# A change to a kernel

A Trainium2 kernel in Tile. Each change is traced through the code before it is run; then its result is given, and at the end why.

## The inputs

From the reference program:

~~~python
D_MODEL = 1024
BATCH = 1
SEQ = 1024
DEPTH = 2
N_A = DEPTH // 2
N_B = DEPTH - N_A
CHUNK = 128
D_GATE = D_MODEL
N_GROUPS = 8
GROUP_DIM = D_GATE // N_GROUPS
N_HEADS = 8
HEAD_DIM = 64
V_DIM = 2 * HEAD_DIM
QK_WIDTH = N_HEADS * 2 * HEAD_DIM
V_WIDTH = N_HEADS * V_DIM
Q_BLOCK = 128
D_FF = int(math.ceil(8 * D_MODEL / 3 / 256) * 256)
EPS = 1e-6
kernel_name = "yoco_gmlp_diffattn_alibi_swiglu"
_drawn_inputs = setup_inputs
def setup_inputs(seed: int = 0) -> dict:
    key = jax.random.key(seed)
    ks = jax.random.split(key, 20)
    f32 = jnp.float32
    def w(k, shape, fan_in):
        return jax.random.normal(k, shape, f32) * (fan_in ** -0.5)
    def gain(k, shape):
        return 1.0 + 0.05 * jax.random.normal(k, shape, f32)
    return {
        "x": jax.random.normal(ks[0], (BATCH, SEQ, D_MODEL), f32),
        "a_norm": gain(ks[1], (N_A, D_MODEL)),
        "a_w_in": w(ks[2], (N_A, D_MODEL, 2 * D_GATE), D_MODEL),
        "a_v_norm": gain(ks[3], (N_A, D_GATE)),
        "a_w_sp": w(ks[4], (N_A, N_GROUPS, CHUNK, CHUNK), CHUNK),
        "a_b_sp": 1.0 + 0.1 * jax.random.normal(ks[5], (N_A, N_GROUPS, CHUNK), f32),
        "a_w_out": w(ks[6], (N_A, D_GATE, D_MODEL), D_GATE),
        "ffn_norm": gain(ks[7], (DEPTH, D_MODEL)),
        "ffn_w_gu": w(ks[8], (DEPTH, D_MODEL, 2 * D_FF), D_MODEL),
        "ffn_w_down": w(ks[9], (DEPTH, D_FF, D_MODEL), D_FF),
        "kv_norm": gain(ks[10], (D_MODEL,)),
        "kv_w": w(ks[11], (D_MODEL, QK_WIDTH + V_WIDTH), D_MODEL),
        "b_norm": gain(ks[12], (N_B, D_MODEL)),
        "b_w_q": w(ks[13], (N_B, D_MODEL, QK_WIDTH), D_MODEL),
        "b_lambda": 0.1 * jax.random.normal(ks[14], (N_B, 4, HEAD_DIM), f32),
        "b_subln": gain(ks[15], (N_B, V_DIM)),
        "b_w_o": w(ks[16], (N_B, V_WIDTH, D_MODEL), V_WIDTH),
        "final_norm": gain(ks[17], (D_MODEL,)),
    }
def setup_inputs(seed=0):
    import zlib
    import numpy as np
    out = dict(_drawn_inputs(seed))
    spreads = {}
    factors = {'b_norm': 2.912}
    for name, (base, spread) in spreads.items():
        noise = np.random.default_rng([zlib.crc32(name.encode()), seed]).standard_normal(out[name].shape)
        drawn = base * np.exp(spread * noise) if base else spread * noise
        out[name] = __import__('jax').numpy.asarray(drawn.astype(out[name].dtype))
    for name, factor in factors.items():
        out[name] = (out[name] * factor).astype(out[name].dtype)
    return out
~~~

## The kernel

This version passes the check below. Parts that the changes do not touch are left out, as marked.

~~~python
import math
from contextlib import ExitStack, contextmanager
import concourse.bass as bass
import concourse.tile as tile
from concourse import mybir
from concourse.masks import make_identity
from concourse._compat import with_exitstack
F32 = mybir.dt.float32
F32R = mybir.dt.float32r
BF16 = mybir.dt.bfloat16
AF = mybir.ActivationFunctionType
ALU = mybir.AluOpType
PSUM = bass.MemoryType.PSUM
P = 128
D = 1024
S = 1024
KD = D // P
# ... lines 18 to 20 left out
H = 8
EPS = 1e-6
BIG = 3.0e38
# ... lines 24 to 26 left out
class Tensor:
# ... lines 28 to 33 left out
    def _keep(self, i):
        if self.kept is not None:
# ... lines 36 to 38 left out
    def note(store, name, i):
        store.setdefault(name, []).append(i.ins)
    @contextmanager
    def keep(self, store, name):
        before = self.kept
        if name:
            self.kept = store.setdefault(name, [])
        yield
        self.kept = before
    def order(self, store, names):
        line = [i for n in names for i in store[n]]
        info = mybir.DependencyInfo(mybir.DependencyClass.NoSync, mybir.DependencyReason.DATA)
        for a, b in zip(line, line[1:]):
            self.tc.add_manual_dep(b, a.name, info, reason="order of issue")
@with_exitstack
def trunk(ctx, tc, out, x, a_norm, w_z, w_u, gv, w_spT, b_sp, w_out, ffn_norm, w_gu, w_down,
          kv_norm, w_k, w_v, b_norm, w_q, b_lambda, b_subln, w_o, final_norm):
    nc = tc.nc
    V, A, G = nc.vector, nc.scalar, nc.gpsimd
    T = Tensor(tc, nc.tensor)
    def pool(stack, name, bufs=1, **kw):
        return stack.enter_context(tc.tile_pool(name=name, bufs=bufs, reuse_waits="tile", **kw))
    def right(stack, name, bufs=1):
        return pool(stack, name, bufs, side="right")
    const = ctx.enter_context(tc.tile_pool(name="const", bufs=1))
    right(ctx, "even").tile([P, 8], F32, name="even")
# ... lines 65 to 75 left out
    A.activation(junk[:, :1], mhalf, AF.Gelu_apprx_tanh)
# ... lines 77 to 84 left out
    def new_x(src=None):
        ts = [xs.tile([P, D], F32, name="x", tag="xs") for _ in range(NT)]
        ts = ts[4:] + ts[:4]
        for t in range(NT):
            if src is not None:
                nc.sync.dma_start(out=ts[t], in_=src[t])
        return ts
    def rstd_of(ss, scale, name):
        m = sm.tile([P, 1], F32, name=name + "_m", tag="s_m")
        V.tensor_scalar(m, ss, scale, EPS, ALU.mult, ALU.add)
# ... lines 95 to 99 left out
    class Norm:
        def __init__(self, c, acc, sq):
            self.c, self.n, self.acc, self.sq, self.parts = c, c.stop - c.start, acc, sq, []
        def add(self, x, last=False):
            part = self.acc if not self.parts else self.sq()
            A.activation(part, x[:, self.c], AF.Square)
# ... lines 106 to 109 left out
        def finish(self, col, row, name=None):
            nt = self.n // P
            with T.keep(line, name and name + ("col",)):
                for j in range(nt):
                    for i, p in enumerate(self.parts):
# ... lines 115 to 117 left out
            if name:
                T.note(line, name + ("mean",), i)
            r = sm.tile([P, 4], F32, name="nr4")
            marks["pow"] = G.tensor_tensor(r[:, :nt], m[:, :nt], mhalf.broadcast_to([P, nt]), op=ALU.pow).ins
            with T.keep(line, name and name + ("row",)):
                for j in range(nt):
                    T.transpose(row[:, j * P:j * P + P], r[:, j:j + 1].broadcast_to([P, P]), ident)
            return r
    def scale(x, c, row, gain=None):
        n = c.stop - c.start
        if gain is None:
            return V.tensor_tensor(x[:, c], x[:, c], row[:, :n], op=ALU.mult)
        return V.scalar_tensor_tensor(x[:, c], x[:, c], gain, row[:, :n], ALU.mult, ALU.mult)
    def split(hi, lo, src):
        A.copy(hi, src)
        return V.tensor_tensor(lo, src, hi.bitcast(F32), op=ALU.subtract)
    def new_hT(*pools):
        hi, lo = [], []
        for h in range(2):
            hp = pools[h % len(pools)]
            hi.append(hp.tile([P, KD, 512], F32R, name="hT_hi", tag="hT"))
            lo.append(hp.tile([P, KD, 512], F32R, name="hT_lo", tag="hT"))
        return hi, lo
    class Pieces:
        def __init__(self, raw_pool, raw_tag, w_pools, pattern):
            self.raw, self.raw_tag, self.w, self.pattern, self.n = raw_pool, raw_tag, w_pools, pattern, 0
        def __call__(self, ap, gain=None, raw=None, parts=1):
            if raw is None:
                raw = self.raw.tile([P, 1024], F32, name="raw", tag=self.raw_tag)
            for c in (slice(0, 512), slice(512, 1024)) if parts == 2 and gain is None else (slice(0, 1024),):
# ... lines 148 to 150 left out
            hi = p.tile([P, 1024], F32R, name="w_hi")
            lo = p.tile([P, 1024], F32R, name="w_lo")
            if gain is None:
                for i in range(parts):
                    c = slice(i * 1024 // parts, (i + 1) * 1024 // parts)
                    split(hi[:, c], lo[:, c], raw[:, c])
            elif gain.shape[1] == 2:
                for k in range(2):
                    c = slice(k * 512, k * 512 + 512)
                    A.activation(hi[:, c], raw[:, c], AF.Copy, scale=gain[:, k:k + 1])
                    i = V.scalar_tensor_tensor(lo[:, c], raw[:, c], gain[:, k:k + 1], hi[:, c].bitcast(F32), ALU.mult, ALU.subtract)
                    T.note(line, ("vlo", self.n), i)
            else:
                v = raw.rearrange("p (k c) -> p k c", c=P)
                G.tensor_tensor(v, v, gain.unsqueeze(2).broadcast_to([P, KD, P]), op=ALU.mult)
                for i in range(parts):
                    c = slice(i * 1024 // parts, (i + 1) * 1024 // parts)
                    split(hi[:, c], lo[:, c], raw[:, c])
            return hi, lo
    def mm3(ps, terms, name=None):
        n = len(terms)
        for i, ((ah, al), (bh, bl)) in enumerate(terms):
# ... lines 173 to 176 left out
    line = {}
    def proj_rows(mmp, hT, get_piece, ncb, post, name, skip=0):
        hi, lo = hT
        for cb in range(ncb):
            ws = [get_piece(cb, kp) for kp in range(4)]
            for t in range(0 if cb else skip, NT):
                h, c = t // 4, slice((t % 4) * P, (t % 4) * P + P)
                ps = mmp.tile([P, 512], F32, name="mm")
                terms = []
                for k in range(KD):
                    wh, wl = ws[k // 2]
                    cs = slice((k % 2) * 512, (k % 2) * 512 + 512)
                    terms.append(((hi[h][:, k, c], lo[h][:, k, c]), (wh[:, cs], wl[:, cs])))
                mm3(ps, terms, (name, cb, t))
                post(cb, t, ps)
    x_v = x.rearrange("(k p) s -> k p s", p=P)
    out_v = out.rearrange("(k p) s -> k p s", p=P)
    fgains = []
    xscr = [tc.dram_tile([NT, P, D], F32, name=f"xscr{i}") for i in range(4)]
    ascr = [tc.dram_tile([7, NF // 2, P, 512], F32, name=f"ascr{i}") for i in range(2)]
    vscr = tc.dram_tile([H, P, NT, 2 * P], F32R, name="vscr")
    oscr = tc.dram_tile([2, P, H, S], F32R, name="oscr")
    def ffn_up(entry, layer, ascr):
        with ExitStack() as st:
            xt = entry.xt
# ... lines 202 to 208 stand in the diff
            for n in ("B11", "B21", "T1", "T2", "B22", "T3", "T4"):
# ... lines 210 to 231 stand in the diff
                    names.insert(i, ("sum", 1, 1, m))
                T.order(line, names)
            else:
                T.order(line, [("outlo", 2, 0), ("sum", 0, 0, 0), ("sum", 0, 0, 1), ("outlo", 2, 1), ("sum", 0, 0, 2), ("sum", 0, 0, 3), ("outlo", 2, 2)])
                wl = lambda i: ("outlo", 6, i)
                sc = lambda k: ("scale", 0, 0, k)
                sm_ = lambda m: ("sum", 0, 1, m)
                b = lambda n, k: ("lo", 0, n, k)
# ... lines 240 to 253 stand in the diff
                A.copy(near, src)
                A.copy(w[:, 0], src)
                T.note(line, name, V.tensor_tensor(w[:, 1], near, w[:, 0].bitcast(F32), op=ALU.subtract))
                return w
            def multiply(ps, w, b, start, name):
                for k in range(4):
                    with T.keep(line, name + (k,)):
                        T.matmul(ps, w[:, 0, k], hi[b][:, k], start=start and k == 0, stop=False, skip_group_check=not start)
                        T.matmul(ps, w[:, 0, k], lo[b][:, k], start=False, stop=False, skip_group_check=not start)
                        T.matmul(ps, w[:, 1, k], hi[b][:, k], start=False, stop=k == 3, skip_group_check=not start)
            def snap(name, src, bufs=1):
                r = op.tile([P, 512], F32, name=name, bufs=bufs)
                A.copy(r, src)
                return r
            def sums(j, gu):
                raw = (raw1 if n_raw[0] % 2 else raw0).tile([P, 2, 2, 4, P], F32, name="graw")
                n_raw[0] += 1
                nc.sync.dma_start(out=raw.rearrange("p a b k c -> p (a b k c)"), in_=w_gu[layer, j, gu])
                a11, a12, a21, a22 = raw[:, 0, 0], raw[:, 0, 1], raw[:, 1, 0], raw[:, 1, 1]
                s4, s3, s2, s1 = (sp.tile([P, 4, P], F32, name=n) for n in ("S4", "S3", "S2", "S1"))
                T.note(line, ("S1", layer, j, gu), G.tensor_tensor(s1, a21, a22, op=ALU.add))
                T.note(line, ("S2", layer, j, gu), G.tensor_tensor(s2, s1, a11, op=ALU.subtract))
                T.note(line, ("S3", layer, j, gu), G.tensor_tensor(s3, a11, a21, op=ALU.subtract))
                return a11, a12, a22, s1, s2, s3, s4
            def sum4(j, gu, a12, s2, s4):
                T.note(line, ("S4", layer, j, gu), G.tensor_tensor(s4, a12, s2, op=ALU.subtract))
            def store(j, g, u, place=None):
                (G if j else V).tensor_tensor(g, g, u, op=ALU.mult)
                if place is not None:
                    nc.sync.dma_start(out=ascr[place, j], in_=g)
            def store_sums(j, a11, a12, a21, a22, room):
                s1, s2, s3, s4 = room
                for to, x, y, op_, place in ((s1, a12, a22, ALU.add, 1), (s2, s1, a11, ALU.subtract, 2), (s3, a11, a12, ALU.subtract, 4),
                                             (s4, a21, s2, ALU.subtract, 3)):
                    G.tensor_tensor(to, x, y, op=op_)
                    nc.sync.dma_start(out=ascr[place, j], in_=to)
            def unit(gu, res):
# ... lines 291 to 296 stand in the diff
                yield
# ... lines 298 to 315 stand in the diff
            SUMS = {}
            def finer(n):
                src = [xt[k + (4 if n == "B21" else 0)][:, h0] for k in range(4)]
                halves = lambda t: t.rearrange("p (k c) -> p k c", k=2)
                names = iter(("c211", "c121", "c210", "c211"))
                f, o = {}, {}
                def room(i):
                    f[i] = halves(xt[i][:, h1] if n == "B21" else op.tile([P, 512], F32, name=next(names)))
                def total(i, x, y):
                    for k in range(2):
                        T.note(line, ("f", layer, n), G.tensor_tensor(f[i][:, k], x(k), y(k), op=ALU.subtract))
                def parts(i):
                    t = xs.tile([P, 2, 2, 256], F32R, name="fine", tag="xs")
                    split(t[:, 0], t[:, 1], f[i])
                    o[i] = t[:, 0], t[:, 1]
                q0, q1 = slice(0, 256), slice(256, 512)
                for i in range(3):
                    room(i)
                total(0, lambda k: src[k][:, q1], lambda k: src[k][:, q0])
                total(2, lambda k: src[k + 2][:, q1], lambda k: src[k][:, q1])
                total(1, lambda k: src[k + 2][:, q1], lambda k: f[0][:, k])
                if n == "T4":
                    parts(0)
                room(3)
                total(3, lambda k: src[k + 2][:, q0], lambda k: f[1][:, k])
                for i in range(n == "T4", 4):
                    parts(i)
                q = lambda k, c: (hi[n][:, k, c], lo[n][:, k, c])
                SUMS[n] = {1: q(slice(0, 2), q0), 2: q(slice(2, 4), q0), 3: q(slice(2, 4), q1), 5: o[0], 6: o[1], 7: o[2], 4: o[3]}
            class Finer:
                def __init__(self, j, n, ag, au, ends):
# ... lines 347 to 349 left out
                    a11, a12, a21, a22 = (t[:, i:i + 2] for t in (ag, au) for i in (0, 2))
                    self.s1 = ps["s1"].tile([P, 2, P], F32, name="s1")
                    G.tensor_tensor(self.s1, a21, a22, op=ALU.add)
                    w = weight(ag, ("w", layer, j, n, 1))
                    self.w = {1: w[:, :, 0:2], 2: w[:, :, 2:4]}
                    G.tensor_tensor(a21, a11, a21, op=ALU.subtract)
                    G.tensor_tensor(a11, self.s1, a11, op=ALU.subtract)
                    G.tensor_tensor(a12, a12, a11, op=ALU.subtract)
                def weights(self, i):
                    if i == 5:
                        self.w[5] = weight(self.s1, ("w", layer, self.j, self.n, 5))
# ... lines 361 to 363 left out
                def mul(self, i):
                    ps, start = self.ps[i], i == 1 or i == 2 and self.n == "B21"
# ... lines 366 to 372 left out
            def pair(j):
                c0, c1 = slice(0, 256), slice(256, 512)
                A_ = [sums(j, gu) for gu in range(2)]
                Z, X = ([mmp[i].tile([P, 512], F32, name="mm") for _ in range(n)] for i, n in ((0, 1), (2, 2)))
                W = mmp[0].tile([P, 2, 256], F32, name="mm")
                Z.append(mmp[0].tile([P, 512], F32, name="mm"))
                def product(ps, src, b, gu, start):
                    multiply(ps, weight(src, ("w", layer, j, gu, b)), b, start, (layer, j, gu, b))
# ... lines 381 to 383 left out
                product(X[0], a11g, "B11", 0, True)
                c11g = snap("c110", X[0], 2)
                product(Z[0], s1g, "T1", 0, True)
                c22g = snap("c220", Z[0])
                sum4(j, 0, a12g, s2g, s4g)
                product(X[0], s2g, "T2", 0, False)
                c12g = snap("c120", X[0])
                product(X[1], a11u, "B11", 1, True)
                c11u = snap("c111", X[1])
                product(X[0], s3g, "T3", 0, False)
                add(c22g, X[0])
                product(Z[0], s4g, "B22", 0, False)
                add(c12g, Z[0])
                product(Z[1], s1u, "T1", 1, True)
                c22u = snap("c221", Z[1])
                sum4(j, 1, a12u, s2u, s4u)
                if j == 1:
                    finer("B21")
                    finer("T4")
                fa = Finer(j, "B21", a12g, a12u, (W[:, 0], W[:, 1]))
                add(c11g[:, c0], fa.mul(1))
                add(c11g[:, c0], fa.mul(2))
                fb = Finer(j, "T4", a22g, a22u, (X[0][:, c0], X[1][:, c0]))
                x = fb.mul(1)
                fb.mul(2)
                c21g = snap("c210", X[0])
                add(c21g[:, c0], x)
                product(X[1], s2u, "T2", 1, False)
                c12u = snap("c121", X[1])
                c21u = op.tile([P, 512], F32, name="c211")
                if j == 1:
                    names = [("d", layer, "T4", 3), ("f", layer, "B21")] + [(s, layer, 1, 0) for s in ("S1", "S2", "S3")]
                    T.order(line, names + [("S1", layer, 1, 1), ("S4", layer, 1, 0), ("f", layer, "T4")])
                for f, cg, cu in ((fa, c11g, c11u), (fb, c21g, c21u)):
                    f.weights(5)
                    z = f.mul(5)
                    if f is fa:
                        add(cu[:, c1], z)
                    else:
                        A.copy(cu[:, c1], z)
# ... lines 424 to 427 left out
                for c in (c11g, c21g, c22g, c12g):
                    A.activation(c, c, AF.Silu)
                product(X[1], s3u, "T3", 1, False)
                add(c22u, X[1])
                for f, cg, cu in ((fa, c11g, c11u), (fb, c21g, c21u)):
                    f.weights(7)
                    x = f.mul(7)
                    if f is fa:
                        both = cu.rearrange("p (i c) -> p i c", i=2)
                        V.tensor_tensor(both, both, x.unsqueeze(1).broadcast_to([P, 2, 256]), op=ALU.add)
                    else:
                        A.copy(cu[:, c0], x)
                        add(cu[:, c1], x)
                    x = f.mul(4)
                    if f is fa:
                        add(cu[:, c0], x)
                add(c21u, X[1])
                store(j, c11g, c11u, 0)
                store(j, c22g, c22u, 6)
                store(j, c21g, c21u, 5)
                product(Z[1], s4u, "B22", 1, False)
                add(c12u, Z[1])
                store(j, c12g, c12u)
                store_sums(j, c11g, c12g, c21g, c22g, (c22u, c12u, c11u, c21u))
# ... lines 452 to 458 stand in the diff
                    names += [(layer, 0, gu, b, k) for k in range(4)]
# ... lines 460 to 485 stand in the diff
            for c in (c11, c22, c12):
                A.activation(c, c, AF.Silu)
            c21 = op.tile([P, 512], F32, name="c210")
            A.activation(c21, X, AF.Silu)
            store(0, c11, d11, 0)
            store(0, c22, d22, 6)
            store(0, c12, d12)
            store(0, c21, X1, 5)
            d21 = op.tile([P, 512], F32, name="c211")
            store_sums(0, c11, c12, c21, c22, (d22, d12, d11, d21))
            for j in range(1, NF // 2):
                pair(j)
    class Steps:
        def __init__(self, half, *parts):
            self.at, self.tiles = [], []
            for pool, name, n in parts:
                t = pool.tile([P, n, 512], F32, name=name, tag=name)
                self.at += [(t, i) for i in range(n)]
            assert len(self.at) == half
        def __getitem__(self, i):
            t, k = self.at[i]
            return t[:, k]
        def load(self, src, cuts):
            i = 0
            for n in cuts:
                t, k = self.at[i]
                assert self.at[i + n - 1] == (t, k + n - 1)
                r = nc.sync.dma_start(out=t[:, k:k + n], in_=src(i, i + n).rearrange("n p c -> p n c"))
                i += n
                yield r
    def ffn_down(layer, ascr, xscr, ending):
        half = NF // 2
        with ExitStack() as st:
            def home(side, name, floats=None, bufs=1):
                p = side(st, f"d{name}{layer}", bufs)
                if floats is not None:
                    p.tile([P, floats], F32, name="pad")
                return p
            if layer:
# ... lines 525 to 527 left out
                w2_p, a0_p = home(pool, "w2"), home(pool, "a0")
                ca_p, cw_p = home(pool, "ca", bufs=3), home(pool, "cw", bufs=3)
                w2b_p, a0b_p = home(pool, "w2b"), home(pool, "a0b")
                a1_p, w4_p = home(right, "a1"), home(right, "w4")
            else:
                w2_p, a0_p, w2b_p, a0b_p = (home(pool, n) for n in ("w2", "a0", "w2b", "a0b"))
# ... lines 534 to 536 left out
                np_, a1_p = home(right, "dn", bufs=2), home(right, "a1")
                home(right, "epad", 2048)
                cw_p, ca_p = home(right, "cw", bufs=3), home(right, "ca", bufs=3)
            W2 = Steps(half, (w2_p, "w2", 5), (w2b_p, "w2b", 6))
            A0 = Steps(half, (a0_p, "a0", 5), (a0b_p, "a0b", 6))
            A1, W3, W4 = (Steps(half, (p, n, half)) for p, n in ((a1_p, "a1"), (w3_p, "w3"), (w4_p, "w4")))
            psp = [[pool(st, f"dps{i}{m}{layer}", 1, space=PSUM) for m in range(4)] for i in range(2)]
# ... lines 544 to 547 left out
            def load(to, src, cuts=(5, 3, 3)):
                return list(to.load(src, cuts))[-1]
            def split(p, src, name, o=None):
                o = p.tile([P, 2, 512], F32R, name="cut") if o is None else o
                A.copy(o[:, 0], src)
                T.note(line, name + ("lo",), V.tensor_tensor(o[:, 1], src, o[:, 0].bitcast(F32), op=ALU.subtract))
                return o
            def operands(acts, ws, name, keep=()):
                return [(split(ca_p, acts[i], name, *keep[2 * i:2 * i + 1]), split(cw_p, ws[i], name, *keep[2 * i + 1:2 * i + 2]))
                        for i in range(half)]
            def multiply(ps, ops, start, c=slice(0, 512), whole=None, name=None):
                n = len(ops)
                whole = n if whole is None else whole
                order = [(i, m) for i in range(whole) for m in range(4)] + [(i, m) for m in range(4) for i in range(whole, n)]
                for at, (i, m) in enumerate(order):
# ... lines 563 to 568 left out
            def product(ps, acts, ws, start, name, then=None, whole=None):
                name = ("product", layer, name)
                ops = operands(acts, ws, name)
                if then is not None:
                    to, x, y = then
                    for i in range(half):
                        s = V.tensor_tensor(to[i], x[i], y[i], op=ALU.subtract)
                        T.order({0: [line[name + ("lo",)][2 * i + 1], s.ins]}, [0])
                multiply(ps, ops, start, whole=whole, name=name)
            def add(ps, half, cb, c=slice(0, 512), after=None, name=None):
                for m in range(4):
                    d = xt[cb * 4 + m][:, half * 512 + c.start:half * 512 + c.stop]
                    i = V.tensor_tensor(d, d, ps[m][:, c], op=ALU.add)
                    if name:
                        T.note(line, ("add", layer, name, m), i)
# ... lines 584 to 590 left out
            with tc.issue_after(load(W4, weight(1, 1)).ins):
                xt = new_x(xscr)
            X = four(psp[0])
            product(X, A0, W2, True, 0, (W2, W3, W2))
            load(A0, act(2))
            add(X, 0, 0)
            Z = four(psp[1])
            product(Z, A1, W2, True, 1, (W2, W4, W2))
            load(A1, act(3))
            add(Z, 1, 1)
            product(X, A0, W2, False, 2, (W3, W4, W3))
            load(A0, act(5))
            add(X, 0, 1)
            product(Z, A1, W4, False, 3)
            load(W4, weight(1, 0))
            load(A1, act(4))
            end = ending(xt, np_, psp[1], a1_p)
            note = lambda half, q=None: lambda k: end.add(half, k, q)
            add(Z, 0, 1, after=note(0), name=3)
            Y = four(psp[1])
            product(Y, A0, W4, True, 4, (W4, W4, W2))
            T.order({0: line["add", layer, 3, 0] + line["product", layer, 4, "lo"][2:3]}, [0])
            add(Y, 0, 0, after=note(0))
            end.finish(0)
            product(X, A1, W3, False, 5, whole=half - 2)
            load(A1, act(6))
            add(X, 1, 1, after=note(1), name=5)
            keep = []
            if layer:
                for p, name, n in ((w2_p, "w2", 2), (w2b_p, "w2b", 3), (a0_p, "a0", 2), (a0b_p, "a0b", 3), (w3_p, "w3", 5), (more_p, "more", 1)):
# ... lines 621 to 623 left out
            T.order({0: line["add", layer, 5, 0] + line["operands", layer, "lo"][2 + 2 * layer:3 + 2 * layer]}, [0])
# ... lines 625 to 628 left out
            end.scale(0)
            for q, c in enumerate(end.cols):
                multiply(X, ops, False, c, 0 if q else half - 3, ("down", layer, q))
                add(X, 1, 0, c, note(1, q), ("last", q))
                if q:
                    end.scale(q)
                end.finish(1 + q)
            end.scale(len(end.cols))
            if layer:
# ... lines 638 to 645 left out
                T.order(line, names)
                T.order(line, [("operands", 1, "lo")] + adds(0) + adds(1))
                first = line["dscale", 1]
                T.order({0: line["acc", 1, 1, 2] + first[:2] + line["down", 1, 2, "mean"] + first[2:] + line["dscale", 2]}, [0])
            return xt
    class Ending:
        def __init__(self, xt, pool, psum, place, layer, cols, spill=None, gain=None):
            self.xt, self.psum, self.place, self.layer, self.cols, self.spill, self.gain = xt, psum, place, layer, cols, spill, gain
# ... lines 654 to 662 left out
        def add(self, half, k, q=None):
            norms = self.norms[1:] if half else self.norms[:1]
            for j in range(len(norms)) if q is None else [q]:
                n = norms[j]
                if self.spill is not None:
                    marks["spill"] = nc.sync.dma_start(out=self.spill[k, :, n.c], in_=self.xt[k][:, n.c]).ins
                last = half and (k == 3 or len(self.cols) > 1 and k < 4)
                i = n.add(self.xt[k], "part" if k == 3 and q and q == len(self.cols) - 1 else last)
                if half and i:
                    T.note(line, ("acc", self.layer, j, k), i)
            if half == 0 and k == 3:
                marks["first"] = marks.get("spill")
        def finish(self, i):
            banks = (1, 2) if i == 1 and self.spill is None else (0, 3)
            cp, self.rows[i] = (self.psum[b].tile([P, 512], F32, name="dn", tag="d") for b in banks)
            self.norms[i].finish(cp, self.rows[i], ("down", self.layer, i))
        def pregain(self, i, ks):
            for k in ks:
                x = self.xt[k][:, self.norms[i].c]
                A.activation(x, x, AF.Copy, scale=self.gain[:, k:k + 1])
        def scale(self, i):
            c, row = self.norms[i].c, self.rows[i]
            n = c.stop - c.start
            own = () if i else range(NT)
            if self.spill is None and i:
                own = (6, 7)
            if own:
                near = self.sq() if self.spill is not None else self.pool.tile([P, 512], F32, name="near", bufs=1)
                A.copy(near[:, :n], row[:, :n])
            y = self.y[i - 1][:, :, :n] if self.gain is not None and i else None
            for k in range(NT):
                x = self.xt[k][:, c]
                to = x if y is None else y[:, k]
                if k in own:
                    T.note(line, ("gscale", self.layer, i, k), G.tensor_tensor(to, x, near[:, :n], op=ALU.mult))
                elif self.gain is None:
                    V.tensor_tensor(to, x, row[:, :n], op=ALU.mult)
                else:
                    T.note(line, ("dscale", i), V.scalar_tensor_tensor(to, x, self.gain[:, k:k + 1], row[:, :n], ALU.mult, ALU.mult))
                if self.spill is None:
                    if y is None:
                        nc.sync.dma_start(out=out_v[k, :, c], in_=to)
                    elif k % 2:
                        nc.sync.dma_start(out=out_v[k - 1:k + 1, :, c].rearrange("k p s -> p k s"), in_=y[:, k - 1:k + 1])
    class Entry:
        def __init__(self, layer, xt, norms, spill, col, row):
            self.layer, self.xt, self.norms, self.spill, self.col, self.row = layer, xt, norms, spill, col, row
            self.n, self.rows, self.names = [0, 0], {}, []
        def post(self, h, m, ps):
            x = self.xt[m]
            T.note(line, ("sum", self.layer, h, m), V.tensor_tensor(x[:, HALF[h]], x[:, HALF[h]], ps, op=ALU.add))
# ... lines 714 to 716 left out
            if self.n[h] == KD:
                T.note(line, ("acc", self.layer, h), i)
        def finish(self, h):
            self.rows[h] = self.row(h)
            self.norms[h].finish(self.col(h), self.rows[h], (f"x{self.layer}", h))
        def scale(self, k, h):
            T.note(line, ("scale", self.layer, h, k), scale(self.xt[k], HALF[h], self.rows[h], fgains[self.layer][:, k:k + 1]))
            return self.xt[k][:, HALF[h]]
    first = ExitStack()
    with ExitStack() as front:
        hp = [right(front, f"hT{h}", 2) for h in (1, 0)][::-1]
        rowp = pool(first, "row0", 2, space=PSUM)
        mmp = pool(front, "mm0", 4, space=PSUM)
        scp = pool(front, "sc0", 1, space=PSUM)
# ... lines 731 to 739 left out
        xt = new_x()
        def load_x(k, h):
            nc.sync.dma_start(out=xt[k][:, HALF[h]], in_=x_v[k, :, HALF[h]])
        def split_x(k, h):
            A.activation(hT[0][h][:, k], xt[k][:, HALF[h]], AF.Copy, scale=ag[:, k:k + 1])
            V.scalar_tensor_tensor(hT[1][h][:, k], xt[k][:, HALF[h]], ag[:, k:k + 1], hT[0][h][:, k].bitcast(F32), ALU.mult, ALU.subtract)
        warm = scp.tile([P, 4, 2, P], F32, name="sc")
# ... lines 747 to 758 left out
        for k in range(KD):
            norms[0].add(xt[k])
        rz, rrow = [], gp.tile([P, S], F32, name="rrow")
        def rows_of(h):
            c, r = (rowp.tile([P, 512], F32, name="row") for _ in range(2))
            rz.append(norms[h].finish(c, r))
            A.copy(rrow[:, HALF[h]], r)
        rows_of(0)
        for k in range(KD):
            load_x(k, 1)
            split_x(k, 1)
            norms[1].add(xt[k])
# ... lines 771 to 779 left out
        sp = gp.tile([P, H, 2, P], F32R, name="sp")
        split(sp[:, :, 0], sp[:, :, 1], wsp_raw.rearrange("p (g c) -> p g c", c=P))
        z = [zp.tile([P, 4, D], F32, name="z") for _ in range(2)]
        def spatial(h):
            for g in range(H):
# ... lines 785 to 787 left out
                split(vh, vl, z[h][:, :, gs])
                ps = scp.tile([P, 4, 2, P], F32, name="sc")
                for j in range(4):
                    T.matmul(ps[:, j], vh[:, j], sp[:, g], start=True, stop=False)
                    T.matmul(ps[:, j], vl[:, j], sp[:, g], start=False, stop=True)
# ... lines 793 to 795 left out
        def post_z(cb, t, ps):
            h, cs = t // 4, slice(cb * 512, cb * 512 + 512)
            zt = z[h][:, t % 4]
            A.activation(zt[:, cs], ps, AF.Gelu_apprx_tanh, scale=rz[h][:, t % 4:t % 4 + 1])
            if cb:
# ... lines 801 to 806 left out
                V.tensor_scalar(zt, zt, mv[:, 0:1], r, ALU.subtract, ALU.mult)
# ... lines 808 to 822 left out
        def both_halves(w, act, post):
            order = (4, 5, 6, 7, 0, 1, 2, 3)
            kept = {}
            for h in range(2):
                for n, m in enumerate(order if not h else (3, 2, 1, 0, 7, 6, 5, 4)):
# ... lines 828 to 834 left out
        def post_u(h, g, ps):
# ... lines 836 to 838 left out
            A.activation(u, u, AF.Gelu_apprx_tanh)
            G.tensor_tensor(z[h][:, :, gs], z[h][:, :, gs], u.rearrange("p (j c) -> p j c", c=P), op=ALU.mult)
        both_halves(w_u, hT, post_u)
        A.activation(junk[:, :1], z[1][:, 0, S - P:S - P + 1], AF.Silu)
# ... lines 843 to 850 left out
        tr = lambda h: rowp.tile([P, 512], F32, name="row")
        to_ffn = Entry(0, xt, norms, xscr[0], tr, tr)
# ... lines 853 to 857 left out
        def operands(name, left, right_):
            ops = []
            for i in range(4):
                o = [wp.tile([P, 2, 512], F32R, name=n) for n in ("w_hi", "w_lo")]
                for t, src in zip(o, (left[i], right_[i])):
                    T.note(line, ("outlo", name, i), split(tokens(t[:, 0]), tokens(t[:, 1]), src))
                ops.append(o)
            return ops
        def product(ps, ops, start, name, whole=4):
            order = [(i, m) for i in range(whole) for m in range(4)] + [(i, m) for m in range(4) for i in range(whole, 4)]
            for at, (i, m) in enumerate(order):
                act, wt = ops[i]
                ms = slice(m * P, m * P + P)
                with T.keep(line, ("out", name, at // 4)):
                    T.matmul(ps[m], wt[:, 0, ms], act[:, 0], start=start and i == 0, stop=False, skip_group_check=not start)
                    T.matmul(ps[m], wt[:, 0, ms], act[:, 1], start=False, stop=False, skip_group_check=not start)
                    T.matmul(ps[m], wt[:, 1, ms], act[:, 0], start=False, stop=i == 3, skip_group_check=not start)
        def four():
            s = scp.tile([P, 2, 512], F32, name="sc")
            r = [rowp.tile([P, 512], F32, name="row") for _ in range(2)]
            return r[0], s[:, 0], s[:, 1], r[1]
        def part(ps, h, cb):
            for m in range(4):
                x = xt[4 * cb + m][:, HALF[h]]
# ... lines 882 to 885 left out
        def combine(engine, to, x, y, op=ALU.subtract, after=None):
            for i in range(4):
                o = engine.tensor_tensor(to[i], x[i], y[i], op=op)
                if engine is G:
                    T.note(line, "outsum", o)
                if after is not None:
                    T.order({0: line["outlo", after, i][-1:] + [o.ins]}, [0])
        X = [mmp.tile([P, 512], F32, name="mm") for _ in range(4)]
        product(X, operands(0, a[0], b[0]), True, 0)
        ops = operands(1, a[2], b[2])
        part(X, 0, 0)
        Y = four()
        product(Y, ops, True, 1, 2)
# ... lines 899 to 902 left out
        whole(Y, 0, 0)
        Z = four()
        product(Z, ops, True, 2)
        combine(V, a[0], a4, a[0], after=2)
        combine(V, b[0], b[3], b4, after=2)
        ops = operands(3, a[0], b[0])
        part(Z, 1, 1)
        product(X, ops, False, 3)
# ... lines 911 to 914 left out
        product(Z, ops, False, 4, 2)
        combine(G, b[3], b[2], b[0])
        T.order(line, ["outsum"])
        ops = operands(5, a[1], b[1])
        whole(Z, 0, 1)
        to_ffn.finish(0)
        product(X, ops, False, 5, 2)
        ops = operands(6, a[3], b[3])
        whole(X, 1, 1)
        product(X, ops, False, 6, 2)
# ... lines 925 to 927 left out
        for i, n in enumerate(("col", "row")):
            names.insert(names.index(("out", 5, 1 + i)) + 1, ("x0", 0, n))
# ... lines 930 to 932 left out
    xt = ffn_down(0, ascr[0], xscr[0], lambda *a: Ending(*a, 0, [slice(0, 512)], spill=xscr[1]))
    second = ExitStack()
    po_p = pool(second, "po", 1, space=PSUM)
    with ExitStack() as mid:
        hp = (pool(mid, "hTa", 2), right(mid, "hTb", 2))
        wq_p = right(mid, "wqk", 4)
        kvg = col(kv_norm, KD, "kvg")
        bg = col(b_norm, KD, "bg")
        with ExitStack() as att:
            mmp = pool(att, "mm1", 2, space=PSUM)
            trp = pool(att, "tr1", 2, space=PSUM)
            scp = pool(att, "sc1", 3, space=PSUM)
            xn = new_hT(*hp)
            with ExitStack() as st:
                wva = pool(st, "wva", 4)
                rawp = pool(st, "rawv", 2)
                piece = Pieces(rawp, "raw", [wva, pool(st, "wvb", 2)], (0, 0, 0, 0, 1, 1))
# ... lines 950 to 978 left out
            for j in range(2):
                V.tensor_tensor_reduce(out=lam4[:, 256:320], in0=lam4[:, j * 128:j * 128 + 64], in1=lam4[:, j * 128 + 64:j * 128 + 128],
                                       scale=1.0, scalar=0.0, op0=ALU.mult, op1=ALU.add, accum_out=ls[:, j:j + 1])
# ... lines 982 to 1026 left out
            def get_w(h, kind):
                if h < H and (h, kind) not in weights:
                    src, g = ((w_k, kvg), (w_q, bg))[kind]
# ... lines 1030 to 1048 left out
            class Block:
# ... lines 1050 to 1055 left out
                        Block.shared[h, self.half] = (op.tile([P, 4, P], F32, name="on"), sm.tile([P, 4], F32, name="s0"),
                                                      sm.tile([P, 4], F32, name="so"))
                    self.on4, self.s0, self.so = Block.shared[h, self.half]
                def scores(self, m):
                    K, _, Q = heads[self.h]
# ... lines 1061 to 1069 left out
                    if m == 0:
                        self.s1 = sm.tile([P, 1], F32, name="s1", tag="s_s1")
# ... lines 1072 to 1077 left out
                    for a, b in cuts:
                        n = max(b - a, 256)
                        ps = scp.tile([P, 512], F32, name="sc")
# ... lines 1081 to 1083 left out
                        V.tensor_tensor_reduce(out=Em[:, a:b], in0=ps[:, :b - a], in1=bias[:, S - L + a:S - L + b],
                                               scale=-1.0, scalar=BIG if nm is None else nm,
# ... lines 1086 to 1234 left out
            xt = new_x()
# ... lines 1236 to 1307 left out
~~~

## The check

Each version is built for the chip and then run in the instruction-level simulator with its race detector on. The run must end, and the outputs must be finite and agree with the reference within bounds. A version can fail by a data race, a semaphore race, a deadlock, NaN or inf, wrong values, a read of memory that it has not written, or a refusal by the build. The simulator fills memory that was never written with NaN and refuses most reads of bytes that still belong to an earlier tile. Tile gives a tile its slot at its first write; tiles of one tag take their slots in the order in which the code first writes them, while other ready work may be reordered; a deadlock over slots is found when the kernel is built.

## Change 1, to the kernel above

~~~diff
--- before.py
+++ after.py
@@ -202,7 +202,7 @@
             order = (("B11", "T1", "T2", "T3", "B22", "S", "w1", "s1"), ("s", "T4", "B21", "raw0", "raw1"))
             if layer:
                 order = (("w1", "raw1", "raw0", "B11", "T1", "T2", "T3", "B21", "S"), ("T4", "s", "B22", "w2", "s1"))
-            ps = {n: (pool, right)[side](st, f"g{n}{layer}", {"w1": 4, "w2": 2}.get(n, 1)) for side in range(2) for n in order[side]}
+            ps = {n: (pool, right)[side](st, f"g{n}{layer}", {"w1": 5 if layer else 6, "w2": 2}.get(n, 1)) for side in range(2) for n in order[side]}
             w1, op, sp, raw1, raw0 = (ps[n] for n in ("w1", "s", "S", "raw1", "raw0"))
             mmp = [pool(st, f"gmm{n}{layer}", 2, space=PSUM) for n in "ZYX"]
             hi, lo = {}, {}
@@ -210,22 +210,31 @@
                 p = ps[n]
                 hi[n] = p.tile([P, 4, 512], F32R, name=n + "h")
                 lo[n] = p.tile([P, 4, 512], F32R, name=n + "l")
-            def put(n, k, src):
-                T.note(line, ("lo", layer, n, k), split(hi[n][:, k], lo[n][:, k], src))
+            def put(n, k, src, near=None):
+                if near is not None:
+                    A.copy(near, src)
+                A.copy(hi[n][:, k], src)
+                src = src if near is None else near
+                T.note(line, ("lo", layer, n, k), V.tensor_tensor(lo[n][:, k], src, hi[n][:, k].bitcast(F32), op=ALU.subtract))
             h0, h1 = HALF
             def difference(name, to, a, b):
                 T.note(line, ("d", layer) + name, (V if name == ("T2", 3) else G).tensor_tensor(to, a, b, op=ALU.subtract))
                 return to
             sources = {
-                "B11": lambda k: entry.scale(k, 0), "B21": lambda k: entry.scale(k + 4, 0), "B22": lambda k: xt[k + 4][:, h1],
+                "B11": lambda k: entry.scale(k, 0), "B21": lambda k: entry.scale(k + 4, 0), "B22": lambda k: entry.scale(k + 4, 1),
                 "T1": lambda k: difference(("T1", k), xt[k][:, h0], entry.scale(k, 1), xt[k][:, h0]),
-                "T2": lambda k: difference(("T2", k), xt[k][:, h0], entry.scale(k + 4, 1), xt[k][:, h0]),
+                "T2": lambda k: difference(("T2", k), xt[k][:, h0], xt[k + 4][:, h1], xt[k][:, h0]),
                 "T3": lambda k: difference(("T3", k), xt[k][:, h1], xt[k + 4][:, h1], xt[k][:, h1]),
                 "T4": lambda k: difference(("T4", k), xt[k][:, h0], xt[k + 4][:, h0], xt[k][:, h0])}
+            n_raw, n_stage = [0], [0]
+            spare = pool(st, "spare", 1, space=PSUM) if layer else None
+            def stage():
+                n_stage[0] += 1
+                return spare.tile([P, 512], F32, name="near") if layer and n_stage[0] % 2 else entry.row(0)
             with tc.high_priority(offset=AHEAD):
-                for n in ("B11", "B21", "T1", "T2"):
+                for n in ("B11", "B21", "B22", "T1", "T2"):
                     for k in range(4):
-                        put(n, k, sources[n](k))
+                        put(n, k, sources[n](k), stage() if n[0] == "T" else None)
             if layer:
                 names = [("scale", 1, 0, k) for k in range(KD)] + [("lo", 1, n, k) for n in ("B11", "B21") for k in range(4)]
                 for i, m in zip((3, 7, 11, 14, 17), range(3, KD)):
@@ -240,14 +249,9 @@
                 T.order(line, [wl(0), wl(1), sm_(4), sm_(5), sc(0), sm_(6), sc(1), sm_(7), sc(2), sc(3), wl(2), wl(3), sc(4), sc(5),
                                b("B11", 0), b("B11", 1), sm_(0), sc(6), b("B11", 2), sm_(1), sc(7), b("B11", 3), sm_(2),
                                b("B21", 0), sm_(3), b("B21", 1), ("acc", 0, 1), b("B21", 2), b("B21", 3)])
-            n_raw, n_stage = [0], [0]
-            spare = pool(st, "spare", 1, space=PSUM) if layer else None
-            def stage():
-                n_stage[0] += 1
-                return spare.tile([P, 512], F32, name="near") if layer and n_stage[0] % 2 else entry.row(0)
             def weight(src, name):
                 w = (ps["w2"] if layer and name[-1] == "B22" else w1).tile([P, 2, *src.shape[1:]], F32R, name="wg")
-                if name[1] == layer and name[2] == 0:
+                if name[1] == layer and name[2] == 0 and name[-1] not in ("T3", "T4"):
                     T.note(line, name, split(w[:, 0], w[:, 1], src))
                     return w
                 near = stage().rearrange("p (k c) -> p k c", c=P)[:, :src.shape[1]]
@@ -291,6 +295,7 @@
                 def product(ps, src, b, start):
                     multiply(ps, weight(src, ("w", layer, 0, gu, b)), b, start, (layer, 0, gu, b))
                 a11, a12, a22, s1, s2, s3, s4 = sums(0, gu)
+                sum4(0, gu, a12, s2, s4)
                 Z, Y, X = (p.tile([P, 512], F32, name="mm") for p in mmp)
                 product(X, a11, "B11", True)
                 c11 = snap(f"c11{gu}", X, 2 - gu)
@@ -298,18 +303,18 @@
                 product(Y, a12, "B21", True)
                 T.note(line, ("c11", layer, 0, gu), V.tensor_tensor(c11, c11, Y, op=ALU.add))
                 yield
+                product(Y, s4, "B22", True)
+                c12 = snap(f"c12{gu}", Y)
+                yield
                 product(Z, s1, "T1", True)
                 c22 = snap(f"c22{gu}", Z)
-                sum4(0, gu, a12, s2, s4)
+                T.note(line, ("c12", layer, 0, gu), V.tensor_tensor(c12, c12, Z, op=ALU.add))
                 yield
                 product(X, s2, "T2", False)
-                c12 = snap(f"c12{gu}", X)
+                V.tensor_tensor(c12, c12, X, op=ALU.add)
                 yield
                 product(X, s3, "T3", False)
                 V.tensor_tensor(c22, c22, X, op=ALU.add)
-                yield
-                product(Z, s4, "B22", False)
-                V.tensor_tensor(c12, c12, Z, op=ALU.add)
                 yield
                 product(X, a22, "T4", False)
                 res += [c11, c12, X, c22]
@@ -452,7 +457,7 @@
             g, u = [], []
             first = [unit(0, g), unit(1, u)]
             names = entry.names
-            for b in ("B11", "B21", "T1", "T2"):
+            for b in ("B11", "B21", "B22", "T1", "T2"):
                 for gu in range(2):
                     with tc.high_priority(offset=2 * AHEAD):
                         next(first[gu])
@@ -460,26 +465,23 @@
             for n, at in zip(("col", "row"), ((1, "B11", 0), (1, "B11", 2)) if layer else ((1, "B11", 1), (1, "B11", 3))):
                 names.insert(names.index((layer, 0, *at)) + 1, (f"x{layer}", 1, n))
             T.order(line, names)
-            for n in ("T3", "B22", "T4"):
+            for n in ("T3", "T4"):
                 for k in range(4):
-                    put(n, k, sources[n](k))
+                    put(n, k, sources[n](k), stage())
                 for gu in range(2):
                     next(first[gu], None)
-            names = [("scale", layer, 1, k) for k in range(4)] + [("w", layer, 0, 0, "T1")]
-            for k in range(4):
-                names += [("lo", layer, "T1", k), ("scale", layer, 1, k + 4)]
-            names.insert(-1, ("w", layer, 0, 1, "T1"))
-            names += [("w", layer, 0, 0, "T2"), ("lo", layer, "T2", 0), ("d", layer, "T2", 3), ("lo", layer, "T2", 1)]
-            names += [("c11", layer, 0, 0), ("lo", layer, "T2", 2), ("lo", layer, "T2", 3)]
-            names += [("w", layer, 0, 1, "T2"), ("c11", layer, 0, 1)]
-            for n in ("T3", "B22", "T4"):
-                names += [("w", layer, 0, 0, n)] + [("lo", layer, n, k) for k in range(4)] + [("w", layer, 0, 1, n)]
+            sc, lo_, w = (lambda k: ("scale", layer, 1, k)), (lambda n, k: ("lo", layer, n, k)), (lambda n, gu: ("w", layer, 0, gu, n))
+            names = [w("B22", 0), sc(4), sc(5), lo_("B22", 0), sc(6), lo_("B22", 1), sc(7), lo_("B22", 2), sc(0), lo_("B22", 3), sc(1), w("B22", 1),
+                     sc(2), sc(3), ("c11", layer, 0, 0), w("T1", 0)] + [lo_("T1", k) for k in range(4)]
+            names += [("c11", layer, 0, 1), w("T1", 1), w("T2", 0)] + [lo_("T2", k) for k in range(3)] + [("d", layer, "T2", 3), lo_("T2", 3)]
+            names += [("c12", layer, 0, 0), w("T2", 1), ("c12", layer, 0, 1)]
+            for n in ("T3", "T4"):
+                names += [w(n, 0)] + [lo_(n, k) for k in range(4)] + [w(n, 1)]
             T.order(line, names)
-            names = [("d", layer, "T1", k) for k in range(4)]
-            names += [("S1", layer, 0, 1)]
-            names += [("d", layer, "T2", k) for k in range(3)] + [("S2", layer, 0, 1)]
-            names += [("d", layer, "T3", k) for k in range(4)] + [("S3", layer, 0, 1), ("S4", layer, 0, 1)]
-            T.order(line, names + [("d", layer, "T4", k) for k in range(4)])
+            names = [("S1", layer, 0, 1), ("S2", layer, 0, 1), ("S4", layer, 0, 0), ("S4", layer, 0, 1)]
+            names += [("d", layer, "T1", k) for k in range(4)] + [("d", layer, "T2", k) for k in range(3)]
+            names += [("S3", layer, 0, 1)] + [("d", layer, n, k) for n in ("T3", "T4") for k in range(4)]
+            T.order(line, names)
             if not layer:
                 T.order({0: line["outsum"][:12] + line["S1", 0, 0, 0]}, [0])
             (c11, c12, X, c22), (d11, d12, X1, d22) = g, u
~~~

### Trace

**Step 1. Inventory, in diff order.**
- Pool dict: `w1` goes from 4 slots to 6 (layer 0) or 5 (layer 1). The `"S"` pool is not in `{"w1": ..., "w2": 2}` and keeps the default 1.
- `put`: optional `near` PSUM staging. ACT copies to `near` and to `hi`, and VectorE subtracts from `near`.
- `sources`: `entry.scale(k + 4, 1)` moves from T2 to B22.
- `n_raw`, `spare`, `stage` move up. B22 joins the early loop, and the T operands get `stage()`.
- `weight`: j = 0 weights for T3 and T4 now take the staged path.
- `unit`: `sum4` moves directly behind `sums`, B22 moves to Y with start True, and c12 is built from Y, then Z, then X.
- - Outer loops gain B22 early and keep T3, T4 late.
- VectorE issue list rebuilt.
- - GpSimd issue list rebuilt: `S1`, `S2` of gu 1, both `S4`, then the `d` entries, with `S3` of gu 1 between those of T2 and T3.

**Step 2. Arithmetic of `unit`.**
Before, X holds a11·B11, then adds s2·T2, and c12 = X + (s1·T1 + s4·B22). After, c12 = s4·B22, `V.tensor_tensor(c12, c12, Z, ...)`, then X is added after T2. The sum is the same. c22 = Z, plus X after T3, is unchanged. X receives B11 (start), T2, T3, T4, with its T4 group last as before. No term is lost.

**Step 3. Does any reader see an unscaled `xt`?**
B22 scales `xt[k+4][:, h1]` in place for k = 0..3. T2 then reads `xt[k + 4][:, h1]`, and T3 reads the same bytes. T1 scales `xt[k][:, h1]`, read later by T3. Each scale is traced before its readers, so the data dependences carry it. The count is 4 + 4 = 8 scales of half 1, as before.

**Step 4. PSUM in Y and the staged operands.**
Y takes B21 with start True, is read into c11, then takes B22 with start True. The second group's first matmul overwrites a sum whose reader precedes it in the code, so the tracked WAR closes it. In `put`, `A.copy(near, src)` writes fp32 to PSUM, and VectorE then has `near` as its one PSUM input beside SBUF `hi`. The Trainium skill's PSUM page allows one PSUM tensor input for VectorE, and GpSimd never sees `near`. `stage()` is defined above its new callers, and `entry.row(0)` gives a [P, 512] tile in layer 0, the same shape as `xt[k][:, h0]`. Operands are legal.

**Step 5. Generator counts.**
`unit` now yields after B11, B21, B22, T1, T2 and T3: six. The first loop has five `next` calls and the second has two with default `None`. The sixth runs T3 and yields; the seventh runs T4 and fills `res`. The count fits.

**Step 6. The S tiles: who holds each slot?**
`s4, s3, s2, s1 = (sp.tile([P, 4, P], F32, name=n) for n in ("S4", "S3", "S2", "S1"))`. The pool is `ps["S"]`, with bufs = 1 and one tag per name. `sums(0, 0)` and `sums(0, 1)` each ask for all four tags. So the gu 1 tile of a tag cannot be first written until every accessor of the gu 0 tile is done.
Accessors of the gu 0 tiles:
- S1: write, read by `S2`(0,0), read by the T1 weight.
- S2: write, read by `S4`(0,0) in `G.tensor_tensor(s4, a12, s2, ...)`, read by the T2 weight.
- S4: write, read by the B22 weight.

For B22, T1 and T2 with j = 0, `weight` takes the `split` path, so the noted VectorE subtract itself reads the S tile.

**Step 7. Was the old order compatible with one slot?**
Old GpSimd list: d T1 ×4, S1(0,1), d T2 ×3, S2(0,1), d T3 ×4, S3(0,1), S4(0,1), d T4. S1(0,1) needs w(T1,0), which sits on VectorE after only its first three `lo T1` entries at most, and those need d T1, already issued. S2(0,1) needs S4(0,0), absent from the list and free to go earlier, and w(T2,0), whose predecessors need d T1 only. S4(0,1) needs w(B22,0), behind `lo T3`, whose d T3 have issued. Every gu 1 write stood behind what frees its slot.

**Step 8. The new GpSimd list, run by hand.**
`names = [("S1", layer, 0, 1), ("S2", layer, 0, 1), ("S4", layer, 0, 0), ("S4", layer, 0, 1)]`, then d T1. The keys are (name, layer, j, gu), so the second entry is gu 1 and the third is gu 0. `T.order` calls `add_manual_dep(b, a.name, ...)` for each neighbouring pair, so S4(0,0) may issue only after S2(0,1).
- S2(0,1) is the first write of the second S2 tile. It needs the only S2 slot.
- That slot is held until S4(0,0) has read gu 0's s2.
- S4(0,0) is behind S2(0,1) by the manual edge.

This two-instruction cycle involves no timing.

**Step 9. Does the earlier `sum4` call rescue it?**
In trace order S4(0,0) now comes before `sums(0, 1)`, which alone would release its read. The manual edge still points from S2(0,1) to S4(0,0), so trace order does not remove the cycle. `T.order(line, names)` is unconditional, so both layers carry it.

**Step 10. Is there a second cycle, apart from that pair?**
The new VectorE list has w(B22,0), scales, w(B22,1), ..., c11(0,0), w(T1,0). S1(0,1) needs the S1 slot, so it needs w(T1,0). That is behind w(B22,1), which reads gu 1's s4, written by S4(0,1), which is behind S1(0,1) on GpSimd and also depends on it through s2. This closes too. Third: S2(0,1) needs w(T2,0), behind `lo T1`, which needs d T1, behind S2(0,1). The list as a whole presumes two slots per S tag.

**Step 11. Remaining places.**
The `w1` growth is 1 or 2 slots of [P, 2, 4, 128] fp32r, 4096 B each. Lines 203 to 209 print the pools but the full SBUF total cannot be formed. `raw0` and `raw1` alternate through `n_raw`, so gu 0 and gu 1 hold separate raw tiles. `entry.names` partly depends on left-out lines, which do not bear on the S slots.

**Step 12. Weighing.**
Arithmetic, scales, operand rules and generator counts hold. The slot cycle of step 8 is certain on every schedule, and steps 10's cycles back it. It would be met while slots are assigned, before any instruction is simulated. The only doubt is an unprinted space overflow being reported sooner. The forecast is a deadlock over the single S2 (and S1) slot.

Verdict before the run: it deadlocks (chance of passing: 6 in 100).

### Result

The version deadlocked.

~~~text
DeadlockException: Deadlock detected!
Tile graw_2822 (needed by I-2823, InstDMACopy from kernel.py::275) is waiting for a slot of tag 'graw' (without tag= or offset=, a tile's tag is its name) of pool 'graw00' (bufs=1); all of that tag's slots are held by graw_2497.
Tile graw_2831 (needed by I-2832, InstDMACopy from kernel.py::275) is waiting for a slot of tag 'graw' (without tag= or offset=, a tile's tag is its name) of pool 'graw10' (bufs=1); all of that tag's slots are held by graw_2527.
Tile S1_2532 (needed by I-2533, InstTensorTensor from kernel.py::278) is waiting for a slot of tag 'S1' (without tag= or offset=, a tile's tag is its name) of pool 'gS0' (bufs=1); all of that tag's slots are held by S1_2502.
If the tiles on a line above must be live at the same time, raise bufs= for their tag or give some of them another tag.
  line 1306, in kernel: with tile.TileContext(nc, schedule_with_timeline_sim=True) as tc:
~~~

## Trying a fix

Step 10 names this: `S1_2532` is gu 1's tile, `S1_2502` gu 0's, in `gS0` with bufs=1. Step 8's S2 cycle needs the same cure: separate room for gu 1's S1 and S2. The idle `c210` and `c211` slots supply it. `graw_2822` and `graw_2831` are later weight loads.

~~~diff
--- before.py
+++ after.py
@@ -275,5 +275,6 @@
                 nc.sync.dma_start(out=raw.rearrange("p a b k c -> p (a b k c)"), in_=w_gu[layer, j, gu])
                 a11, a12, a21, a22 = raw[:, 0, 0], raw[:, 0, 1], raw[:, 1, 0], raw[:, 1, 1]
-                s4, s3, s2, s1 = (sp.tile([P, 4, P], F32, name=n) for n in ("S4", "S3", "S2", "S1"))
+                other = {"S2": "c211", "S1": "c210"} if j == 0 and gu else {}
+                s4, s3, s2, s1 = ((op if n in other else sp).tile([P, 4, P], F32, name=other.get(n, n)) for n in ("S4", "S3", "S2", "S1"))
                 T.note(line, ("S1", layer, j, gu), G.tensor_tensor(s1, a21, a22, op=ALU.add))
                 T.note(line, ("S2", layer, j, gu), G.tensor_tensor(s2, s1, a11, op=ALU.subtract))
@@ -477,9 +478,9 @@
             names += [("c12", layer, 0, 0), w("T2", 1), ("c12", layer, 0, 1)]
             for n in ("T3", "T4"):
-                names += [w(n, 0)] + [lo_(n, k) for k in range(4)] + [w(n, 1)]
+                names += [lo_(n, k) for k in range(4)] + [w(n, 0), w(n, 1)]
             T.order(line, names)
             names = [("S1", layer, 0, 1), ("S2", layer, 0, 1), ("S4", layer, 0, 0), ("S4", layer, 0, 1)]
             names += [("d", layer, "T1", k) for k in range(4)] + [("d", layer, "T2", k) for k in range(3)]
-            names += [("S3", layer, 0, 1)] + [("d", layer, n, k) for n in ("T3", "T4") for k in range(4)]
+            names += [("d", layer, "T3", k) for k in range(4)] + [("S3", layer, 0, 1)] + [("d", layer, "T4", k) for k in range(4)]
             T.order(line, names)
             if not layer:
~~~

gu 1's S1 and S2 no longer wait, and S4 frees after `w(B22, 0)`. Two hidden cycles are mended too: T3 and T4 weight stages come after four `put` stages in code, so `lo` must precede `w`; S3(0,1) must follow d T3. No SBUF is added. The larger `w1` may still overflow, and left-out lines decide layer 1's row slots. Chance of passing: 72 in 100.

The patched version passed the check.

The pass confirms that the whole patch builds, runs and agrees with the reference; it was not run on a chip. It cures the slot cycle. The two changes in the second hunk were not tested alone, so their two cycles remain inferred from the code. Given up: gate 0's weight subtracts for T3 and T4 now wait for all four `lo` entries of their own operand, and S3(0,1) waits for all of T3's `d` entries. The feared `w1` overflow did not occur.

## Why change 1 failed

Rule, from the section on the check: Tile gives a slot at first write, and same-tag tiles are first written in code order. A manual order must therefore not put a first write ahead of a reader that frees its slot. The old GpSimd list put nothing that such a reader needs behind the gate 1 sum waiting for it, and the old `weight` staged no T3 or T4 weight at j = 0. Staging brings these under the same rule.

On a chip. The build stops while the instructions are being ordered, so no program exists and nothing reaches a chip.

The trace in hindsight. The forecast was right. Step 10's S1 chain is the one the message shows; step 8's S2 chain is real in the code, but the message does not name it. Step 7 is loose where it puts the old `w(T1,0)` "after only its first three `lo T1` entries at most": it stood after four scales and before all four `lo T1` entries, so zero. Step 7 is false where it says that the predecessors of the old `w(T2,0)` "need d T1 only": `w(T1,1)` stood before it and needs S1(0,1), which the old GpSimd list issued ahead of S2(0,1). Its conclusion survives. Step 10 overstates with "two slots per S tag": S4(0,1) waits only for `w(B22,0)`, first on its list, and the patched version keeps one S4 slot. Step 4 checked `near` for operand legality and shape, and no step checked its slots, so the trace missed the likely cycle of staged T3 and T4 weights, and with it that of S3(0,1) ahead of d T3. Step 12's space doubt is settled by the patched version: it adds no SBUF, keeps the larger `w1` and passes.

To carry over. When manual order lists are rewritten around single-slot tags or newly staged operands, check for each new tile's first write that every reader releasing the slot's previous holder can issue before it, in both engines' lists together.
